# A change to a kernel

A Trainium2 kernel in Tile. Each change is traced through the code before it is run; then its result is given, and at the end why.

## The inputs

From the reference program:

~~~python
D_MODEL = 1024
BATCH = 1
SEQ = 512
DEPTH = 2
CHUNK = 64
N_MIXERS = 2
N_MAMBA = (DEPTH + 1) // 2
N_RWKV = DEPTH // 2
N_VRES = max(N_RWKV - 1, 0)
D_FF = 2816
FFN_HALF = 0.5
NORM_EPS = 1e-6
N_NORMS = 6
M_EXPAND = 2
M_D_INNER = M_EXPAND * D_MODEL
M_HEADDIM = 64
M_HEADS = M_D_INNER // M_HEADDIM
M_GROUPS = 8
M_HPG = M_HEADS // M_GROUPS
M_D_STATE = 128
M_D_CONV = 4
M_CONV_DIM = M_D_INNER + 2 * M_GROUPS * M_D_STATE
M_D_IN_PROJ = M_D_INNER + M_CONV_DIM + M_HEADS
M_DT_MIN = 0.001
M_DT_MAX = 0.1
M_NORM_EPS = 1e-5
R_HEAD = 64
R_HEADS = D_MODEL // R_HEAD
R_DECAY_LORA = 64
R_AAA_LORA = 64
R_MV_LORA = 32
R_GATE_LORA = 128
R_N_SHIFT = 6
R_LNX_EPS = 64e-5
R_L2_EPS = 1e-12
kernel_name = "hybrid_mamba2_rwkv7_macaron_sandwich"
_first_inputs = setup_inputs
_narrow_inputs = setup_inputs
~~~

The reference program's inputs, by name, type and shape:

~~~text
x: float32 [1, 512, 1024]
norms: float32 [2, 6, 1024]
ffn_w_in: float32 [2, 2, 1024, 5632]
ffn_w_out: float32 [2, 2, 2816, 1024]
m_in_proj: float32 [1, 1024, 6176]
m_conv_w: float32 [1, 4, 4096]
m_conv_b: float32 [1, 4096]
m_dt_bias: float32 [1, 32]
m_A_log: float32 [1, 32]
m_D: float32 [1, 32]
m_norm_w: float32 [1, 2048]
m_out_proj: float32 [1, 2048, 1024]
r_mix: float32 [1, 6, 1024]
r_w_rkv: float32 [1, 3, 1024, 1024]
r_w_o: float32 [1, 1024, 1024]
r_w0: float32 [1, 1024]
r_w1: float32 [1, 1024, 64]
r_w2: float32 [1, 64, 1024]
r_a0: float32 [1, 1024]
r_a1: float32 [1, 1024, 64]
r_a2: float32 [1, 64, 1024]
r_v0: float32 [0, 1024]
r_v1: float32 [0, 1024, 32]
r_v2: float32 [0, 32, 1024]
r_g1: float32 [1, 1024, 128]
r_g2: float32 [1, 128, 1024]
r_k_k: float32 [1, 1024]
r_k_a: float32 [1, 1024]
r_r_k: float32 [1, 16, 64]
r_lnx_w: float32 [1, 1024]
r_lnx_b: float32 [1, 1024]
~~~

## The kernel

This version passes the check below. Parts that the changes do not touch are left out, as marked.

~~~python
# ... lines 1 to 4 stand in the diff
import concourse.tile as tile
from concourse import mybir
from concourse.bass_utils import run_bass_kernel_spmd
F32 = mybir.dt.float32
F32R = mybir.dt.float32r
I32 = mybir.dt.int32
AF = mybir.ActivationFunctionType
ALU = mybir.AluOpType
PSUM = bass.MemoryType.PSUM
DRAM = bass.MemoryType.DRAM
P = 128
T = 512
HT = 256
HALF = (slice(0, 256), slice(256, 512))
SLAB = 1024
D = 1024
KD = D // P
# ... lines 22 to 33 left out
V_AL = V_DT + 1
V_MIX = V_AL + 32
V_W0 = V_MIX + 48
V_A0 = V_W0 + 8
V_KK = V_A0 + 8
V_KA = V_KK + 8
# ... lines 40 to 42 left out
V_END = V_LB + 8
# ... lines 44 to 46 left out
R_END = 1536
NP = 8
DECAY = float(np.exp(-0.5))
REPS = 64e-5
class Stream:
    def __init__(self, nc, raw, split, aps, ahead=6, split_ahead=4):
# ... lines 53 to 58 stand in the diff
        while len(self.loaded) < min(upto + 1, self.limit):
            ap = self.aps[len(self.loaded)]
            n = ap.shape[-1]
            t = self.raw.tile([P, SLAB], F32, tag="raw", name=f"raw{len(self.loaded)}")
            self.nc.sync.dma_start(t[:, :n], ap)
            self.loaded.append((t, n))
    def _split(self, upto):
        while len(self.parts) < min(upto + 1, self.limit):
            i = len(self.parts)
            self._load(i)
            t, n = self.loaded[i]
# ... lines 70 to 76 stand in the diff
    def resume(self):
        self.limit = len(self.aps)
        self._load(self.pos + 3)
    def get(self):
        i = self.pos
        self.pos += 1
        self._load(i + self.ahead)
        self._split(i + self.split_ahead)
        return self.parts[i]
class Stage:
    TAIL = 4
    def __init__(self, t, gi, scale):
        self.t, self.nc, self.gi, self.scale = t, t.nc, gi, scale
    def slabs(self):
        raise NotImplementedError
    def pre_x(self, hf, k):
        t, sl = self.t, HALF[hf]
        if hf == 0:
# ... lines 95 to 97 left out
            self.x.append((t.slot("xh", F32R), t.slot("xl", F32R)))
        g = t.vec[:, self.gi * 8 + k: self.gi * 8 + k + 1]
        xh, xl = self.x[k]
        self.nc.scalar.mul(xh[:, sl], t.h[k][:, sl], g)
        t.stt(xl[:, sl], t.h[k][:, sl], g, xh[:, sl].bitcast(F32), ALU.mult, ALU.subtract)
    def pre_rs(self, hf):
        self.nc.scalar.copy(self.rs[:, HALF[hf]], self.t.h_rstd(HALF[hf]))
    def head(self, hf):
        pass
    def body(self, nxt):
        raise NotImplementedError
class Trunk:
    def __init__(self, ctx, tc, ins, out, plan=("ffn0", "mamba", "ffn1", "ffn2", "rwkv", "ffn3")):
        nc = self.nc = tc.nc
        self.tc, self.ins = tc, ins
        self.const = ctx.enter_context(tc.tile_pool(name="const", bufs=1))
        self.small = ctx.enter_context(tc.tile_pool(name="small", bufs=4))
        self.ps = ctx.enter_context(tc.tile_pool(name="ps", bufs=8, space=PSUM))
        self.dram = ctx.enter_context(tc.tile_pool(name="dram", bufs=1, space=DRAM))
        raw = ctx.enter_context(tc.tile_pool(name="raw", bufs=4))
        split = ctx.enter_context(tc.tile_pool(name="split", bufs=8))
# ... lines 119 to 122 left out
        self.stream = Stream(nc, raw, split, [ap for s in stages for ap in s.slabs()])
        self.h = [self.slot("h") for _ in range(KD)]
        x = ins["x"].rearrange("p (k t) -> p k t", k=KD)
        self.vec = self.const.tile([P, V_END], F32, tag="vec", name="vec")
        self.cst = self.const.tile([P, C_END], F32, tag="cst", name="cst")
        nc.scalar.dma_start(self.vec, ins["vec"])
        for hf in range(2):
# ... lines 130 to 136 left out
        for hf in range(2):
# ... lines 138 to 141 left out
        for i, st in enumerate(stages):
            st.body(stages[i + 1] if i + 1 < len(stages) else Output(self, out))
    def slot(self, name, dtype=F32):
        return self.slots.tile([P, T], dtype, tag="s", name=name)
    def bank(self, name):
        return self.ps.tile([P, T], F32, tag="ps", name=name)
    def mm(self, out, lhsT, rhs, start, stop=True):
        self.nc.tensor.matmul(out, lhsT, rhs, start=start, stop=stop, skip_group_check=True)
    def mm3(self, out, w, x, start, stop):
        self.mm(out, w[0], x[0], start, False)
        self.mm(out, w[0], x[1], False, False)
        self.mm(out, w[1], x[0], False, stop)
    def parts(self, t):
        hh, hl = self.slot("hh", F32R), self.slot("hl", F32R)
# ... lines 156 to 158 left out
    def tt(self, out, a, b, op, eng=None):
        (eng or self.nc.vector).tensor_tensor(out=out, in0=a, in1=b, op=op)
    def stt(self, out, a, s, b, op0, op1):
        self.nc.vector.scalar_tensor_tensor(out=out, in0=a, scalar=s, in1=b, op0=op0, op1=op1)
# ... lines 163 to 175 left out
    def rows(self, acc, rb, ssq, nb, mean, eps):
# ... lines 177 to 184 left out
        for b in range(nb):
            self.mm(rb[:, b * P:(b + 1) * P], r[:, b:b + 1].broadcast_to([P, P]), self.ident, start=(b == 0))
        return rb
    def new_rs(self):
        self.rs_bank = self.bank("rs_bank")
    def h_rstd(self, sl, fast=False):
        nc = self.nc
        sqs = []
        for k in range(KD):
            s2 = self.slot("sq")[:, :HT]
            nc.scalar.square(s2, self.h[k][:, sl])
            if k % 2 if fast and k < 6 else k and not fast:
                self.tt(sqs[-1], sqs[-1], s2, ALU.add, nc.gpsimd)
            else:
                sqs.append(s2)
        b = self.rs_bank
        return self.rows(b[:, :8], b[:, HT:], sqs, 2, 1.0 / D, EPS)
    def post_norm(self, hf, acc, gi, scale, nxt):
        nc = self.nc
        sl = HALF[hf]
        tg = [self.slot("tg") for _ in range(4)]
        sq = self.slot("sq")
        for mp in range(4):
            a = acc[mp]
            if mp == 0:
                nc.scalar.square(sq, a)
            else:
                s2 = self.slot("sq2")
                nc.scalar.square(s2, a)
                self.tt(sq, sq, s2, ALU.add, nc.vector if mp == 3 else nc.gpsimd)
            for j in range(2):
                k = 2 * mp + j
                nc.vector.tensor_scalar(out=tg[mp][:, j * HT:(j + 1) * HT], in0=a[:, j * HT:(j + 1) * HT],
                                        scalar1=self.vec[:, gi * 8 + k: gi * 8 + k + 1], scalar2=None, op0=ALU.mult)
        if hf == 0:
            self.new_rs()
        b = self.rs_bank
        rb = self.rows(b[:, :8], b[:, HT:], [sq[:, :HT], sq[:, HT:]], 2, 1.0 / D / scale ** 2, EPS / scale ** 2)
        for k in range(KD):
            t = tg[k // 2][:, (k % 2) * HT:(k % 2 + 1) * HT]
# ... lines 225 to 233 stand in the diff
            self.mm3(o, [a[:, ms] for a in w], [a[:, HALF[hf]] for a in x], k == 0 and m % 2 == 0, k == nk - 1)
        for k in range(nk - tail):
            w = self.stream.get()
            x = get(k)
# ... lines 238 to 249 stand in the diff
            nxt.pre_rs(hf)
    def proj(self, outs, x, t0, n, m=P, step=P, first=True):
        for k in range(KD):
            for o, w, c in outs:
                self.mm3(o, [a[:, c + k * step: c + k * step + m] for a in w], [a[:, t0:t0 + n] for a in x[k]],
                         first and k == 0, k == KD - 1)
class Output(Stage):
    def __init__(self, t, out):
        self.t, self.nc = t, t.nc
        self.o = out.rearrange("p (k t) -> p k t", k=KD)
    def pre_x(self, hf, k):
        (self.nc.sync if k % 2 else self.nc.scalar).dma_start(self.o[:, k, HALF[hf]], self.t.h[k][:, HALF[hf]])
    def pre_rs(self, hf):
        pass
class Ffn(Stage):
    HEAD = 2
    def slabs(self):
        f = {0: 0, 4: 1, 6: 2, 10: 3}[self.gi]
        return [self.t.ins["win"][f, j] for j in range(2 * KF)] + [self.t.ins["wout"][f, j] for j in range(KF)]
    def head(self, hf):
        t = self.t
        if hf == 0:
            self.hw = [t.stream.get() for _ in range(2 * self.HEAD)]
            self.hb, self.hid = [], {}
        banks = [t.bank("head") for _ in range(self.HEAD)]
        for k in range(KD):
            for j in range(self.HEAD):
                for i in range(2):
                    ms = slice(k * P, (k + 1) * P)
                    t.mm3(banks[j][:, HALF[i]], [a[:, ms] for a in self.hw[2 * j + i]],
                          [a[:, HALF[hf]] for a in self.x[k]], k == 0 and i == 0, k == KD - 1)
        self.hb.append(banks)
    def gate(self, j, sl, n, gu):
# ... lines 283 to 286 left out
        t.tt(g, gu[0], self.rs[:, sl], ALU.mult)
# ... lines 288 to 292 left out
        for hf in range(2):
# ... lines 294 to 303 left out
class Mamba(Stage):
    def slabs(self):
        ins = self.t.ins
# ... lines 307 to 326 left out
        nc.scalar.activation(e, e, AF.Exp, scale=-1.0)
# ... lines 328 to 337 left out
    def body(self, nxt):
        t, nc = self.t, self.nc
        vec, rs = t.vec, self.rs
# ... lines 341 to 366 left out
        pr = t.bank("acumr")
        for c in range(4):
            t.mm(pr[:MH, c * P:(c + 1) * P], da[:, c * MH:(c + 1) * MH], t.tri, c == 0)
        ar = t.slot("ar")
# ... lines 371 to 384 left out
        def project(g):
            res = []
            for s in range(3):
                if g == 0 and s == 0:
                    raws = raw0
                else:
                    raws = []
                    for i in range(2):
                        o = t.bank("pj")
                        t.proj([(o, t.stream.get(), 0)], self.x, 0, T)
                        r = t.slot("raw")
                        t.tt(r, o, rs, ALU.mult)
                        raws.append(r)
                        if i == 0:
                            yield None
                for i, r in enumerate(raws):
                    if s == 0:
                        res.append(conv(r, 16 + 8 * i + g))
                    elif s == 1:
                        res.append(conv(r, 2 * g + i))
                    else:
                        nc.scalar.activation(r, r, AF.Silu)
                        res.append(r)
                yield None
            yield res
        def ssd(g, Bf, Cf, x0, x1, z0, z1):
            heads = range(4 * g, 4 * g + 4)
            hs = slice(4 * g, 4 * g + 4)
            rows, erows = [], []
# ... lines 414 to 457 left out
            st = []
# ... lines 459 to 470 left out
            ys, sqs = [], []
            for q, (xf, zf) in enumerate(((x0, z0), (x1, z1))):
                py = t.bank("y")
                for c in range(4):
                    for part in range(2):
                        if part and not c:
                            continue
                        for hh in range(2):
                            hl = 2 * q + hh
# ... lines 480 to 483 left out
                            else:
                                t.mm(o, st[c - 1][:, hl * 64:hl * 64 + 64], erows[hl][:, c * P:(c + 1) * P], False)
                y = t.slot("y")
                t.stt(y, xf, vec[:, V_D + 2 * g + q: V_D + 2 * g + q + 1], py, ALU.mult, ALU.add)
                t.tt(y, y, zf, ALU.mult, nc.gpsimd)
                s2 = t.slot("sq")
                nc.scalar.square(s2, y)
                ys.append(y)
                sqs.append(s2)
                yield
            t.tt(sqs[0], sqs[0], sqs[1], ALU.add, nc.gpsimd)
            yield
            rb = t.rows(t.bank("g_acc"), t.bank("g_rb"), [sqs[0]], 4, 1.0 / 256, MEPS)
            for q in range(2):
                nw = vec[:, V_NW + 2 * g + q: V_NW + 2 * g + q + 1]
                t.stt(ys[q], ys[q], nw, rb, ALU.mult, ALU.mult)
                nc.sync.dma_start(yn_d[2 * g + q], ys[q])
            yield
        prev = None
        for g in range(MG + 1):
            cur = None
            if g < MG:
                for cur in project(g):
                    if prev is not None:
                        next(prev, None)
            if prev is not None:
                for _ in prev:
                    pass
            prev = ssd(g, *cur) if cur is not None else None
        def get(k):
            y = t.slot("yn")
            nc.sync.dma_start(y, yn_d[k])
            return t.parts(y)
        t.out_phase(get, 2 * MG, self.gi + 1, self.scale, nxt)
class Rwkv(Stage):
    HEAD = 4
    TAIL = 6
    def slabs(self):
# ... lines 522 to 555 stand in the diff
        if hf == 0:
            self.hw = [t.stream.get() for _ in range(self.HEAD)]
            self.om = t.small.tile([P, 48], F32, tag="om", name="om", bufs=1)
# ... lines 559 to 570 stand in the diff
        vec = t.vec
        ps = lambda i, v: vec[:, v + i: v + i + 1]
        ls = lambda z, c: z[:, c * 64:(c + 1) * 64]
        h_d = t.dram.tile([KD, P, T], F32, tag="rh", name="rh")
        k_d = t.dram.tile([NP, P, T], F32, tag="rk", name="rk")
        gd = t.dram.tile([P, 4, NP, P], F32, tag="rgd", name="rgd")
# ... lines 577 to 581 left out
        for j in range(3):
            z = t.slot("rc")
            nc.sync.dma_start(z, t.ins["rcst"][:, j * T:(j + 1) * T])
            rc.append(z)
        for k in range(KD):
            nc.sync.dma_start(h_d[k], t.h[k])
        scan_mask = rc[0]
        m_ab, m_g = rc[1][:, 0:P], rc[1][:, P:P + 256]
        bones, cmat, sel = rc[2][:, 0:P], rc[2][:, P:2 * P], rc[2][:, 2 * P:2 * P + 2]
        sm = lambda nm, n: t.small.tile([P, n], F32, tag=nm, name=nm, bufs=1)
        hka, ka1, hwa = sm("hka", 8), sm("ka1", 8), sm("hwa", 16)
        nc.vector.tensor_scalar(out=hka, in0=vec[:, V_KA:V_KA + 8], scalar1=0.5, scalar2=None, op0=ALU.mult)
        nc.vector.tensor_scalar(out=ka1, in0=hka, scalar1=-1.0, scalar2=1.0, op0=ALU.mult, op1=ALU.add)
        nc.vector.tensor_scalar(out=hwa, in0=vec[:, V_W0:V_W0 + 16], scalar1=0.5, scalar2=None, op0=ALU.mult)
# ... lines 596 to 602 stand in the diff
                t.mm(acc[:, c:c + 2], sq[:, b * P:(b + 1) * P], sel, first and b == 0)
        def head_rows(out, r, j, nb):
            for b in range(nb):
                for h in range(2):
                    c = 2 * (nb * j + b) + h
                    t.mm(out[h * 64:h * 64 + 64, b * P:(b + 1) * P], r[:, c:c + 1].broadcast_to([P, 64]),
                         t.ident, b == 0)
            return out
        def key_out(i, bank):
            k, sq = t.slot("k"), t.slot("sq")
            nc.scalar.copy(k, bank)
            nc.scalar.activation(sq, bank, AF.Square, scale=ps(i, V_KK))
            nc.sync.dma_start(k_d[i], k)
            return sq
        def project(x):
# ... lines 618 to 642 stand in the diff
        wah = t.parts(hid)
# ... lines 644 to 649 stand in the diff
            z = t.stream.split.tile([P, SLAB], F32, tag=tag, name="abd")
            nc.gpsimd.memset(z, 0.0)
            abd.append(z)
        def lora2(rows, i):
            o = t.bank("lora2")
            t.mm3(o, [a[rows, i * P:(i + 1) * P] for a in w2a2], [a[rows, :] for a in wah], True, True)
            return o
        c8 = lambda z: z.rearrange("p (c t) -> p c t", c=8)
        qs = lambda z: z.rearrange("p (q s t) -> p q s t", q=4, s=2)
        near = lambda z: z.rearrange("p (q s t) -> p q s t", q=4, s=4)[:, :, 1:3, :]
        far = lambda z: z.rearrange("p (q s t) -> p q s t", q=4, s=4)[:, :, ::3, :]
        st, ks = {}, {}
# ... lines 662 to 685 stand in the diff
            nc.vector.tensor_scalar(out=a4[:, :, :, 0:1], in0=k4[:, :, :, 0:1], scalar1=-1.0, scalar2=None, op0=ALU.mult)
            b5 = abd[i % 2].rearrange("p (q s h t) -> p q s h t", q=4, s=2, h=2)
# ... lines 688 to 710 stand in the diff
            nc.sync.dma_start(gd[:, :, i, :], c4(gs))
        def invert():
            am = [t.slot("am") for _ in range(4)]
            gsrc = gd.rearrange("(c b s) q i (h t) -> c b (q i h) s t", c=2, b=2, h=2)
            for c2 in range(2):
                for bb in range(2):
# ... lines 717 to 719 left out
            tm = [t.stream.raw.tile([P, 32, 32], F32, tag="raw", name="tm") for _ in range(2)]
# ... lines 721 to 726 left out
            yield
            for s in range(1, 31):
                n = 31 - s
                for b in range(2):
                    t3 = tp[:, b, :s * n].rearrange("p (r t) -> p r t", r=s)
                    arow = am[2 * b + s // 16][:, (s % 16) * 32 + s + 1:(s % 16) * 32 + 32]
                    t.tt(t3, tm[b][:, 0:s, s:s + 1].broadcast_to([P, s, n]),
                         arow.unsqueeze(1).broadcast_to([P, s, n]), ALU.mult)
                    t.tt(tm[b][:, 0:s, s + 1:], tm[b][:, 0:s, s + 1:], t3, ALU.add)
                yield
            for b in range(2):
                nc.sync.dma_start(td[:, b], tm[b])
            rt = [t.slot("rt") for _ in range(2)]
            for j in range(2):
                nc.vector.tensor_copy(rt[j].rearrange("p (t s) -> p t s", t=16),
# ... lines 742 to 778 stand in the diff
        arb, tz = [], []
        for b in range(2):
            z2 = [t.stream.raw.tile([P, SLAB], F32, tag="raw", name="arb") for _ in range(2)]
            for z in z2:
                nc.gpsimd.memset(z, 0.0)
            arb.append([z2[j // 2][:, (j % 2) * T:(j % 2 + 1) * T] for j in range(4)])
            tz.append([t.slot("tz") for _ in range(2)])
            for z in tz[-1]:
                nc.gpsimd.memset(z, 0.0)
        sb = [t.slot("S") for _ in range(2)]
        for z in sb:
            nc.gpsimd.memset(z, 0.0)
        ys = [t.slot("y") for _ in range(NP)]
# ... lines 792 to 795 left out
        def load(cq, gq):
            un = units[cq, gq] = {"ar": [], "bk": []}
            for j in range(2):
                for nm, src in (("ar", ard), ("bk", bkd)):
                    z = t.slot(nm)
                    nc.sync.dma_start(z.rearrange("p (i x) -> p i x", i=2), src[cq, gq, :, 2 * j:2 * j + 2, :])
                    un[nm].append(z)
            for il in range(4):
                for h in range(2):
                    hp = slice(64 * h, 64 * h + 64)
                    nc.sync.dma_start(arb[gq][il][hp].rearrange("p (c h t) -> p c h t", c=2, h=2)[:, :, h, :],
                                      ard[cq, gq, hp, il, :].rearrange("p (c t) -> p c t", c=2))
        def prep(cq, gq):
            un = units[cq, gq]
            ar, bk, bd, tzz = un["ar"], un.pop("bk"), arb[gq], tz[gq]
            un["tz"] = tzz
            r11 = t.slot("r11")
            for c2 in range(2):
                ha = 1 - c2
                for bb in range(2):
                    dst = tzz[c2][ha * 64 + bb * 32:ha * 64 + bb * 32 + 32].rearrange("p (j t) -> p j t", j=8)
                    nc.sync.dma_start(dst[:, :, bb * 32:bb * 32 + 32],
                                      tsrc[c2, cq, gq * 4:gq * 4 + 4, :, bb].rearrange("i h s t -> s (i h) t"))
                nc.sync.dma_start(r11[ha * 64:ha * 64 + 32, :256].rearrange("p (j t) -> p j t", j=8),
                                  rsrc[c2, cq, gq * 4:gq * 4 + 4].rearrange("i h s t -> s (i h) t"))
            gs = []
            g4 = [t.stream.split.tile([P, SLAB], F32, tag="whi" if gq else "wlo", name="G") for _ in range(2)]
            for il in range(4):
                pm = t.bank("gram2")
                for c2 in range(2):
                    t.mm(pm[:, c2 * 256:(c2 + 1) * 256], part(bk, il)[:, c2 * P:(c2 + 1) * P],
                         bd[il][:, c2 * 256:(c2 + 1) * 256], c2 == 0)
                g = g4[il // 2][:, (il % 2) * T:(il % 2 + 1) * T]
                v = lambda z: z.rearrange("p (c h x) -> p c h x", c=2, h=2)
                t.tt(v(g), v(pm), m_g.rearrange("p (c x) -> p c x", c=2).unsqueeze(2).broadcast_to([P, 2, 2, P]), ALU.mult)
                gs.append(g)
                yield
            un["G"] = gs
            sav = [t.slot("sav") for _ in range(2)]
            pv = t.bank("vT")
            for il in range(4):
                for c2 in range(2):
                    t.mm(pv[c2 * 64:c2 * 64 + 64, il * P:(il + 1) * P], ls(vs[4 * gq + il], 2 * cq + c2), cmat, il == 0)
            for c2 in range(2):
                hv, ha = slice(c2 * 64, c2 * 64 + 64), slice(64 - c2 * 64, P - c2 * 64)
# ... lines 841 to 847 stand in the diff
                v = lambda z: z.rearrange("p (i c x) -> p i c x", i=2, c=2)
                i0 = 4 * gq + 2 * j
                t.tt(v(z), v(bk[j]), epc[:, i0:i0 + 2, 2 * cq:2 * cq + 2].unsqueeze(3).broadcast_to([P, 2, 2, P]),
                     ALU.mult, nc.gpsimd)
                bh.append(z)
            rk = t.slot("rk")
            for il in range(4):
                i = 4 * gq + il
                rv = rk[:, il * P:(il + 1) * P]
                for c2 in range(2):
                    o = 192 * c2
                    t.stt(rv[:, c2 * 64:c2 * 64 + 64], part(ar, il)[:, o:o + 64], ps(i, V_RK), part(bk, il)[:, o:o + 64],
                          ALU.mult, ALU.mult)
            yield
            pz = t.bank("Z")
            for c2 in range(2):
                r0 = (1 - c2) * 64
                for j in range(8):
                    g0 = c2 * 256 + (j % 2) * P + (1 - c2) * 64 + 32
                    t.mm(pz[r0 + 32:r0 + 64, j * 32:(j + 1) * 32], gs[j // 2][r0:r0 + 32, g0:g0 + 32],
                         r11[r0:r0 + 32, j * 32:(j + 1) * 32], j == 0)
            z = t.slot("z")
            for c2 in range(2):
                r0 = (1 - c2) * 64
                nc.scalar.copy(z[r0 + 32:r0 + 64, :256], pz[r0 + 32:r0 + 64, :256])
            yield
            bt = []
            for c2 in range(2):
                pb = t.bank("bT")
# ... lines 877 to 879 left out
                nc.scalar.copy(b, pb)
                bt.append(b)
                yield
            un["bt"] = bt
            pt = t.bank("T12")
            for c2 in range(2):
                r0 = (1 - c2) * 64
                for j in range(8):
                    t.mm(pt[r0:r0 + 32, j * 32:(j + 1) * 32], z[r0 + 32:r0 + 64, j * 32:(j + 1) * 32],
# ... lines 889 to 892 left out
                                      pt[r0:r0 + 32, :256].rearrange("p (j t) -> p j t", j=8))
            yield
            po = t.bank("bonus")
            t.mm(po, bones, rk, True)
            for il in range(4):
                vt = vs[4 * gq + il][:, cq * P:(cq + 1) * P]
# ... lines 899 to 905 stand in the diff
            v3 = lambda z: z.rearrange("p (i x) -> p i x", i=4)
            hcol = lambda j: slice(j * 64, j * 64 + 64)
            for c2 in range(2):
                n = 2 * cq + c2
                ha, hr = slice(64 - c2 * 64, P - c2 * 64), slice(c2 * 64, c2 * 64 + 64)
                gcol = lambda j, k: slice(c2 * 256 + (j % 2) * P + k * 64, c2 * 256 + (j % 2) * P + k * 64 + 64)
                sav = un["sav"][c2]
                xy = t.bank("xy")
                for il in range(4):
                    a = un["ar"][il // 2][:, (il % 2) * 256 + c2 * P:(il % 2) * 256 + (c2 + 1) * P]
                    t.mm(xy[:, il * P:(il + 1) * P], a, s[:, il * P:(il + 1) * P], il == 0)
                sd = t.slot("sd")
                t.tt(v3(sd), v3(s), epc[:, 4 * gq:4 * gq + 4, n].unsqueeze(2).broadcast_to([P, 4, P]), ALU.mult, nc.gpsimd)
                for j in range(8):
                    t.mm(xy[ha, hcol(j)], gs[j // 2][:, gcol(j, 1 - c2)], sav[:, hcol(j)], False)
                xs = t.slot("xs")
                nc.scalar.copy(xs, xy)
                yield
                psa = t.bank("sa")
                for j in range(8):
                    t.mm(psa[ha, hcol(j)], un["tz"][c2][:, hcol(j)], xs[:, hcol(j)], j == 0)
                nc.vector.tensor_copy(sav[ha], psa[ha])
                yield
                pss = t.bank("sp")
                for il in range(4):
                    cs = slice(il * P, (il + 1) * P)
                    t.mm(pss[:, cs], un["bt"][c2][:, cs], sav[:, cs], il == 0)
                for h in range(2):
                    q = lambda z: v3(z)[h * 64:h * 64 + 64, :, h * 64:h * 64 + 64]
                    t.tt(q(s), q(sd), q(pss), ALU.add)
                yield
                for j in range(8):
                    t.mm(xy[hr, hcol(j)], gs[j // 2][:, gcol(j, c2)], sav[:, hcol(j)], False)
                nc.scalar.copy(yt[hr], xy[hr])
                yield
            py = t.bank("yT")
            for il in range(4):
                nc.tensor.transpose(py[:, il * P:(il + 1) * P], yt[:, il * P:(il + 1) * P], ident)
            for il in range(4):
                nc.vector.tensor_copy(ys[4 * gq + il][:, cq * P:(cq + 1) * P], py[:, il * P:(il + 1) * P])
# ... lines 946 to 951 stand in the diff
            for gq in range(2):
                for il in range(4):
                    i = 4 * gq + il
                    sq = t.slot("sq")[:, :HT]
                    nc.scalar.square(sq, ys[i][:, sl])
                    col_sums(acc, i, sq, 2, i == 0)
                    if il % 2:
                        yield
            ms, r = (t.small.tile([P, 32], F32, tag=nm, name=nm) for nm in ("ms", "rr"))
            nc.vector.tensor_scalar(out=ms, in0=acc[:, :32], scalar1=1.0 / 64, scalar2=REPS, op0=ALU.mult, op1=ALU.add)
            t.rsqrt(r, ms)
            yield
            for i in range(NP):
                y = ys[i][:, sl]
                b = t.bank("fin")
                t.mm3(b[:, :HT], [a[:, i * P:(i + 1) * P] for a in g2], [a[:, sl] for a in gh], True, True)
                t.tt(y, y, head_rows(b[:, HT:], r, i, 2), ALU.mult)
# ... lines 969 to 1004 stand in the diff
    a["x"] = f("x")[0].T.reshape(KD, P, T).transpose(1, 0, 2).reshape(P, KD * T)
    a["win"] = f("ffn_w_in").reshape(4, KD, P, 2, KF, P).transpose(0, 4, 3, 2, 1, 5).reshape(4, 2 * KF, P, KD * P)
    a["wout"] = f("ffn_w_out").reshape(4, KF, P, D)
    w = f("m_in_proj")[0]
    a["mdt"] = w[:, 6144:].reshape(KD, P, MH).transpose(1, 0, 2).reshape(P, KD * MH)
    tiles = w[:, :6144].reshape(KD, P, 48, P).transpose(2, 1, 0, 3)
# ... lines 1011 to 1013 left out
    a["min"] = tiles[order].reshape(48, P, KD * P)
    a["mout"] = f("m_out_proj")[0].reshape(16, P, D)
    col = lambda v, n: v.reshape(n, P).T
    dtb = np.zeros((P, 1), np.float32)
    dtb[:MH, 0] = f("m_dt_bias")[0]
    a["vec"] = np.concatenate([
        f("norms").reshape(12, KD, P).transpose(2, 0, 1).reshape(P, 96),
# ... lines 1021 to 1026 left out
        f("r_mix")[0].reshape(6, KD, P).transpose(2, 0, 1).reshape(P, 48),
        *[col(f(n)[0].reshape(-1), 8) for n in ("r_w0", "r_a0", "r_k_k", "r_k_a", "r_r_k", "r_lnx_w", "r_lnx_b")],
    ], axis=1)
    sl = lambda v: v.reshape(KD, P, -1).transpose(1, 0, 2).reshape(P, -1)
    z = np.zeros((D, 64), np.float32)
    a["rl1"] = np.stack([sl(np.concatenate(v, axis=1)) for v in ((f("r_w1")[0], z), (z, f("r_a1")[0]), (f("r_g1")[0],))])
    a["rl2"] = np.stack([np.concatenate([f("r_w2")[0], f("r_a2")[0]], axis=0), f("r_g2")[0]])
    w = f("r_w_rkv")[0][[1, 0, 2]]
    a["rkrv"] = w.reshape(3, KD, P, 8, P).transpose(0, 3, 2, 1, 4).reshape(24, P, KD * P)
    a["rwo"] = f("r_w_o")[0].reshape(8, P, D)
# ... lines 1037 to 1040 left out
    c[:, R_SCAN:R_SCAN + T] = one(np.arange(T) % 64 != 0)
# ... lines 1042 to 1048 left out
        np.eye(P, dtype=np.float32), np.ones((P, P), np.float32), np.triu(np.ones((P, P), np.float32)),
    ], axis=1)
    return {k: np.ascontiguousarray(v) for k, v in a.items()}
def kernel(**inputs):
    nc = bacc.Bacc("TRN2", target_bir_lowering=False, num_devices=1)
    arrays = layouts(inputs)
    ins = {k: nc.dram_tensor(f"in_{k}_dram", v.shape, mybir.dt.from_np(v.dtype), kind="ExternalInput").ap()
# ... lines 1056 to 1062 left out
~~~

## The check

Each version is built for the chip and then run in the instruction-level simulator with its race detector on. The run must end, and the outputs must be finite and agree with the reference within bounds. A version can fail by a data race, a semaphore race, a deadlock, NaN or inf, wrong values, a read of memory that it has not written, or a refusal by the build. The simulator fills memory that was never written with NaN and refuses most reads of bytes that still belong to an earlier tile. Tile gives a tile its slot at its first write; tiles of one tag take their slots in the order in which the code first writes them, while other ready work may be reordered; a deadlock over slots is found when the kernel is built. The race detector takes semaphore waits and drains, with what follows from them, as order. Queue order serves between TensorE's matmuls and transposes, except in the row-tile case below; on another engine it does not order a compute instruction's write after an earlier compute instruction's read, whatever the distance. It also counts as data races, when nothing orders them, two engines on one PSUM bank and 32-partition quadrant, reads included; two matmuls from different row tiles of one tiling mode into one bank and quadrant; and two Pool instructions in which different Q7 cores both read or both write the same 16 partitions, the cores being counted from each operand's start partition. A wait on an engine's compute instruction covers its earlier compute instructions. Most reads of SBUF or PSUM bytes last written under another tensor's name are refused, padding included.

## Change 1, to the kernel above

~~~diff
--- before.py
+++ after.py
@@ -1,4 +1,5 @@
 from contextlib import ExitStack
+from itertools import chain
 import numpy as np
 import concourse.bass as bass
 import concourse.bacc as bacc
@@ -53,6 +54,7 @@
         self.nc, self.raw, self.split, self.aps = nc, raw, split, aps
         self.loaded, self.parts = [], []
         self.pos = 0
+        self.lo_eng = nc.vector
         self.ahead, self.split_ahead = ahead, split_ahead
         self.limit = len(aps)
     def _load(self, upto):
@@ -70,7 +72,7 @@
             hi = self.split.tile([P, SLAB], F32R, tag="whi", name=f"whi{i}")
             lo = self.split.tile([P, SLAB], F32R, tag="wlo", name=f"wlo{i}")
             self.nc.scalar.copy(hi[:, :n], t[:, :n])
-            self.nc.vector.tensor_tensor(out=lo[:, :n], in0=t[:, :n], in1=hi[:, :n].bitcast(F32), op=ALU.subtract)
+            self.lo_eng.tensor_tensor(out=lo[:, :n], in0=t[:, :n], in1=hi[:, :n].bitcast(F32), op=ALU.subtract)
             self.parts.append((hi, lo))
     def pause_after(self, n):
         self.limit = self.pos + n
@@ -225,9 +227,9 @@
             self.tt(t, t, rb, ALU.mult)
             self.tt(self.h[k][:, sl], self.h[k][:, sl], t, ALU.add, nc.vector if k == 0 else nc.gpsimd)
             nxt.pre_x(hf, k)
-    def out_phase(self, get, nk, gi, scale, nxt, tail=0):
+    def out_phase(self, get, nk, gi, scale, nxt, tail=0, side=None):
         tail = tail or nxt.TAIL
-        acc = [[self.bank(f"acc{hf}{mp}") for mp in range(4)] for hf in range(2)]
+        acc = [[self.bank(f"acc{hf}{mp}") for mp in range(4)] for hf in range(1 if side else 2)]
         def mm(hf, m, k, w, x):
             o = acc[hf][m // 2][:, (m % 2) * HT:(m % 2 + 1) * HT]
             ms = slice(m * P, (m + 1) * P)
@@ -238,12 +240,24 @@
             for m in range(KD):
                 for hf in range(2):
                     mm(hf, m, k, w, x)
-        ws = [self.stream.get() for _ in range(tail)]
-        xs = [get(k) for k in range(nk - tail, nk)]
+        ws, xs = [], []
         for hf in range(2):
-            steps = [(m, i) for m in range(KD) for i in range(tail)]
-            for m, i in sorted(steps, key=lambda s: s[1]) if tail == nk and hf == 0 else steps:
-                mm(hf, m, nk - tail + i, ws[i], xs[i])
+            if hf == 0:
+                for k in range(nk - tail, nk):
+                    ws.append(self.stream.get())
+                    xs.append(get(k))
+                    if side:
+                        for m in range(KD):
+                            mm(hf, m, k, ws[-1], xs[-1])
+                            next(side, None)
+            if side and hf == 0:
+                for _ in side:
+                    pass
+                acc.append([self.bank(f"acc1{mp}") for mp in range(4)])
+            else:
+                for m in range(KD):
+                    for i in range(tail):
+                        mm(hf, m, nk - tail + i, ws[i], xs[i])
             self.post_norm(hf, acc[hf], gi, scale, nxt)
         for hf in range(2):
             nxt.head(hf)
@@ -522,34 +536,28 @@
         ins = self.t.ins
         k, r, v = ([ins["rkrv"][8 * m + j] for j in range(8)] for m in range(3))
         (w1, a1, g1), (w2a2, g2) = ([ins[n][j] for j in range(c)] for n, c in (("rl1", 3), ("rl2", 2)))
-        return k[:6] + [w1] + k[6:] + [a1, w2a2] + r + v[:1] + [g1] + v[1:] + [g2] + [ins["rwo"][j] for j in range(8)]
+        return k[:6] + [w1] + k[6:] + [a1, w2a2] + r + v[:5] + [g1] + v[5:] + [g2] + [ins["rwo"][j] for j in range(8)]
     def pre_x(self, hf, k):
         pass
     def pre_rs(self, hf):
         pass
-    def mix1(self, i, k, sl, hh, hl):
-        t, u = self.t, self.u[k]
-        c = i * 8 + k
+    def mix(self, i, sl, xs, ks=range(KD)):
+        t, prev = self.t, None
         a, b = max(sl.start, 1), sl.stop
-        m = t.slot("xm")
-        self.nc.scalar.mul(m[:, sl], u[:, sl], self.om[:, c:c + 1])
-        t.stt(m[:, a:b], u[:, a - 1:b - 1], t.vec[:, V_MIX + c:V_MIX + c + 1], m[:, a:b], ALU.mult, ALU.add)
-        self.nc.scalar.copy(hh[:, sl], m[:, sl])
-        t.tt(hl[:, sl], m[:, sl], hh[:, sl].bitcast(F32), ALU.subtract, self.nc.gpsimd if k % 2 else self.nc.vector)
-    def pair(self):
-        return self.t.slot("xmh", F32R), self.t.slot("xml", F32R)
-    def mixed(self, i, ks=range(KD)):
-        res = []
+        def split(k, m, x):
+            self.nc.scalar.copy(x[0][:, sl], m[:, sl])
+            t.tt(x[1][:, sl], m[:, sl], x[0][:, sl].bitcast(F32), ALU.subtract, self.nc.gpsimd if k % 2 else self.nc.vector)
         for k in ks:
-            res.append(self.pair())
-            self.mix1(i, k, slice(0, T), *res[-1])
-        return res
-    def low(self, out, i, first, last):
-        t, w = self.t, self.t.stream.get()
-        for k in range(KD):
-            x = self.pair()
-            self.mix1(i, k, slice(0, T), *x)
-            t.mm3(out, [a[:, k * P:(k + 1) * P] for a in w], x, first and k == 0, last and k == KD - 1)
+            c, u, m = i * 8 + k, self.u[k], t.slot("xm")
+            if len(xs) <= k:
+                xs.append((t.slot("xmh", F32R), t.slot("xml", F32R)))
+            self.nc.scalar.mul(m[:, sl], u[:, sl], self.om[:, c:c + 1])
+            t.stt(m[:, a:b], u[:, a - 1:b - 1], t.vec[:, V_MIX + c:V_MIX + c + 1], m[:, a:b], ALU.mult, ALU.add)
+            if prev:
+                split(*prev)
+            prev = k, m, xs[k]
+            yield
+        split(*prev)
     def head(self, hf):
         t = self.t
         t0, sl = hf * HT, HALF[hf]
@@ -559,12 +567,14 @@
             self.nc.vector.tensor_scalar(out=self.om, in0=t.vec[:, V_MIX:V_MIX + 48], scalar1=-1.0, scalar2=1.0,
                                          op0=ALU.mult, op1=ALU.add)
             self.u = [t.slot("u") for _ in range(KD)]
-            self.xk = [self.pair() for _ in range(KD)]
+            self.xk = []
             self.pk = [t.bank("pk") for _ in range(self.HEAD)]
         rb = t.h_rstd(sl, True)
+        mx = self.mix(2, sl, self.xk)
         for k in range(KD):
             t.stt(self.u[k][:, sl], t.h[k][:, sl], t.vec[:, self.gi * 8 + k: self.gi * 8 + k + 1], rb, ALU.mult, ALU.mult)
-            self.mix1(2, k, sl, *self.xk[k])
+            next(mx)
+        next(mx, None)
         t.proj([(o[:, sl], w, 0) for o, w in zip(self.pk, self.hw)], self.xk, t0, HT, first=hf == 0)
     def body(self, nxt):
         t, nc = self.t, self.nc
@@ -596,7 +606,7 @@
         epc = t.small.tile([P, NP, 8], F32, tag="epc", name="epc", bufs=1)
         kss = sm("kss", 64)
         t.stream.split_ahead = 3
-        t.stream.pause_after(24)
+        t.stream.pause_after(25)
         def col_sums(acc, j, sq, nb, first):
             for b in range(nb):
                 c = 2 * (nb * j + b)
@@ -618,25 +628,30 @@
             o = t.bank("pj")
             t.proj([(o, t.stream.get(), 0)], x, 0, T)
             return o
-        sqs = [key_out(i, self.pk[i]) for i in range(4)]
-        o = project(self.xk)
-        sqs.append(key_out(4, o))
+        def low(out, x, first, last):
+            w = t.stream.get()
+            for k in range(KD):
+                t.mm3(out, [a[:, k * P:(k + 1) * P] for a in w], x[k], first and k == 0, last and k == KD - 1)
+        xw, xa, x, xv, xg = [], [], [], [], []
+        allt = slice(0, T)
+        mx = chain(self.mix(1, allt, xw), self.mix(4, allt, xa), self.mix(0, allt, x))
+        def step(g, n=1):
+            for _ in range(n):
+                next(g, None)
+        sqs = {i: key_out(i, self.pk[i]) for i in range(4)}
         kacc = t.bank("kacc")
-        for i in range(4):
-            col_sums(kacc, i, sqs[i], 4, i == 0)
-        o = project(self.xk)
-        sqs.append(key_out(5, o))
         pw = t.bank("lora")
-        self.low(pw, 1, True, False)
-        o = project(self.xk)
-        sqs.append(key_out(6, o))
-        for i in (4, 5):
-            col_sums(kacc, i, sqs[i], 4, False)
-        o = project(self.xk)
-        sqs.append(key_out(7, o))
-        self.low(pw, 4, False, True)
-        for i in (6, 7):
-            col_sums(kacc, i, sqs[i], 4, False)
+        for i in range(4, 8):
+            o = project(self.xk)
+            for j in list(sqs):
+                col_sums(kacc, j, sqs.pop(j), 4, j == 0)
+            step(mx, 5)
+            sqs[i] = key_out(i, o)
+            if i == 5:
+                low(pw, xw, True, False)
+        col_sums(kacc, 7, sqs.pop(7), 4, False)
+        low(pw, xa, False, True)
+        step(mx, 4)
         hid = t.slot("lh")
         nc.scalar.activation(hid[0:64], pw[0:64], AF.Tanh)
         nc.scalar.copy(hid[64:P], pw[64:P])
@@ -644,6 +659,7 @@
         nc.vector.tensor_scalar(out=kss, in0=kacc[:, :64], scalar1=1e-24, scalar2=None, op0=ALU.max)
         kr_n = sm("krn", 64)
         t.rsqrt(kr_n, kss)
+        step(mx, 9)
         w2a2 = t.stream.get()
         abd = []
         for tag in ("whi", "wlo"):
@@ -662,24 +678,28 @@
         def load_k(i):
             ks[i] = t.slot("k")
             nc.sync.dma_start(ks[i], k_d[i])
+        def rates(i):
+            lw, la = lora2(slice(0, 64), i), lora2(slice(64, P), i)
+            st[i] = [t.slot("sg"), t.slot("al"), t.slot("ep"), head_rows(t.bank("hrow"), kr_n, i, 4)]
+            sg, al = st[i][:2]
+            nc.scalar.activation(sg, lw, AF.Tanh, scale=0.5, bias=hwa[:, i:i + 1])
+            nc.scalar.activation(al, la, AF.Tanh, scale=0.5, bias=hwa[:, 8 + i:9 + i])
         def decay(i):
-            sg, al = t.slot("sg"), t.slot("al")
-            nc.scalar.activation(sg, lora2(slice(0, 64), i), AF.Tanh, scale=0.5, bias=hwa[:, i:i + 1])
-            nc.scalar.activation(al, lora2(slice(64, P), i), AF.Tanh, scale=0.5, bias=hwa[:, 8 + i:9 + i])
+            sg, al, e, _ = st[i]
             nc.vector.tensor_scalar(out=sg, in0=sg, scalar1=1.0, scalar2=None, op0=ALU.add)
             nc.vector.tensor_tensor_scan(out=sg, data0=scan_mask, data1=sg, initial=0.0, op0=ALU.mult, op1=ALU.add)
-            e = t.slot("ep")
             nc.scalar.activation(e, sg, AF.Exp, scale=-0.5 * DECAY)
             nc.scalar.activation(sg, sg, AF.Exp, scale=0.5 * DECAY)
-            nc.vector.tensor_copy(epc[:, i, :], c8(e)[:, :, 63])
-            st[i] = al, e, sg
-        def operands(i, pr):
-            al, e, en = st.pop(i)
+        def operands(i):
+            en, al, e, rows = st.pop(i)
             k = ks.pop(i)
             ar = t.stream.split.tile([P, SLAB], F32, tag="whi", name="ars")
             bk = t.stream.split.tile([P, SLAB], F32, tag="wlo", name="bks")
-            kr = t.slot("kr")
-            t.stt(kr, k, ps(i, V_KK), head_rows(t.bank("hrow"), kr_n, i, 4), ALU.mult, ALU.mult)
+            kr, m = t.slot("kr"), t.slot("m")
+            nc.scalar.activation(m, al, AF.Identity, scale=hka[:, i:i + 1], bias=ka1[:, i:i + 1])
+            t.stt(kr, k, ps(i, V_KK), rows, ALU.mult, ALU.mult)
+            t.tt(m, m, k, ALU.mult, nc.gpsimd)
+            t.tt(far(bk), qs(m), qs(en), ALU.mult, nc.gpsimd)
             a4, k4, e4 = near(ar), qs(kr), qs(e)
             for s in range(2):
                 t.stt(a4[:, :, s, 1:], k4[:, :, s, 1:], -1.0, e4[:, :, s, :63], ALU.mult, ALU.mult)
@@ -688,23 +708,24 @@
             for h in range(2):
                 hp = slice(h * 64, h * 64 + 64)
                 nc.scalar.copy(b5[hp, :, :, h, :], a4[hp])
-            m = t.slot("m")
-            nc.vector.tensor_scalar(out=m, in0=al, scalar1=hka[:, i:i + 1], scalar2=ka1[:, i:i + 1], op0=ALU.mult, op1=ALU.add)
             t.stt(al, al, 1.0, kr, ALU.add, ALU.mult)
             for s in range(2):
                 t.stt(near(bk)[:, :, s], qs(al)[:, :, s], 0.5, qs(en)[:, :, s], ALU.mult, ALU.mult)
-            t.tt(far(ar), qs(pr), e4, ALU.mult)
-            t.tt(m, m, k, ALU.mult, nc.gpsimd)
-            t.tt(far(bk), qs(m), qs(en), ALU.mult, nc.gpsimd)
+            nc.vector.tensor_copy(epc[:, i, :], c8(e)[:, :, 63])
+            st[i] = ar, bk, e
+        def finish_ops(i, pr):
+            ar, bk, e = st[i]
+            t.tt(far(ar), qs(pr), qs(e), ALU.mult)
             for d, z in ((ard, ar), (bkd, bk)):
                 nc.sync.dma_start(d[:, i // 4, :, i % 4, :].transpose([1, 0, 2]), z.rearrange("p (q x) -> p q x", q=4))
-            st[i] = bk
         def gram(i):
-            bk, bd = st.pop(i), abd[i % 2]
+            bk, bd = st.pop(i)[1], abd[i % 2]
             pm = t.bank("gram")
             for c in range(8):
                 c2, cq = c % 2, c // 2
                 t.mm(pm[c2 * 64:c2 * 64 + 64, cq * P:(cq + 1) * P], near(bk)[:, cq, c2, :], bd[:, c * P:(c + 1) * P], cq == 0)
+            return pm
+        def keep(i, pm):
             gs = t.slot("gs")
             c4 = lambda z: z.rearrange("p (c t) -> p c t", c=4)
             t.tt(c4(gs), c4(pm), m_ab.unsqueeze(1).broadcast_to([P, 4, P]), ALU.mult)
@@ -742,37 +763,43 @@
                                       tm[0][:, :, j * 16:(j + 1) * 16].transpose([0, 2, 1]))
                 nc.sync.dma_start(rd[:, j * 16:(j + 1) * 16, :], rt[j].rearrange("p (t s) -> p t s", t=16))
             yield
-        x, xv, vs, pr = self.mixed(0), [], [], {}
-        inv = None
+        vs, pr = [], None
+        inv = iter(())
+        mx = chain(self.mix(3, allt, xv), self.mix(5, allt, xg))
         load_k(0)
         for n in range(2 * NP):
             if n + 1 < NP:
                 load_k(n + 1)
-            if 0 <= n - 1 < NP:
-                operands(n - 1, pr.pop(n - 1))
-            if n == NP + 1:
+            if n < NP:
+                rates(n)
+            if 1 <= n <= NP:
+                operands(n - 1)
+                finish_ops(n - 1, pr)
+            if n < NP:
+                decay(n)
+            t.stream.lo_eng = nc.gpsimd if NP - 2 <= n < 2 * NP - 1 else nc.vector
+            o = project(x if n < NP else xv)
+            if 1 <= n <= NP:
+                pm = gram(n - 1)
+            if n >= 3:
+                step(mx, 2)
+            if 1 <= n <= NP:
+                keep(n - 1, pm)
+            if n == NP:
                 inv = invert()
             if n < NP:
-                decay(n)
-            if n >= 5 and len(xv) < KD:
-                xv += self.mixed(3, range(2 * n - 10, 2 * n - 8))
-            o = project(x if n < NP else xv)
-            if 0 <= n - 1 < NP:
-                gram(n - 1)
-            if n < NP:
-                pr[n] = o
+                pr = o
             else:
+                step(inv, 5)
                 v = t.slot("v")
                 nc.scalar.copy(v, o)
                 vs.append(v)
-            if n == NP:
+            if n == 2 * NP - 4:
                 pg = t.bank("lorag")
-                self.low(pg, 5, True, True)
+                low(pg, xg, True, True)
                 hid = t.slot("lg")
                 nc.scalar.activation(hid, pg, AF.Sigmoid)
                 gh = t.parts(hid)
-            for _ in range(6 if inv else 0):
-                next(inv, None)
         for _ in inv:
             pass
         ident = t.ident
@@ -841,7 +868,6 @@
                 nc.scalar.copy(sav[c2][hv], pv[hv])
                 nc.gpsimd.memset(sav[c2][ha], 0.0)
             un["sav"] = sav
-            yield
             bh = []
             for j in range(2):
                 z = t.slot("bh")
@@ -899,7 +925,7 @@
                 t.tt(vt, vt, po[:, il * P:(il + 1) * P], ALU.mult)
             un["y"] = t.slot("yt")
             yield
-        def chain(cq, gq):
+        def advance(cq, gq):
             un = units[cq, gq]
             s = sb[gq]
             gs, yt = un["G"], un["y"]
@@ -946,6 +972,7 @@
             del units[cq, gq]
             yield
         xo = []
+        g2 = t.stream.get()
         def finish(hf):
             sl = HALF[hf]
             acc = t.bank("vacc")
@@ -969,36 +996,42 @@
                 nc.vector.tensor_scalar(out=y, in0=y, scalar1=ps(i, V_LW), scalar2=ps(i, V_LB), op0=ALU.mult, op1=ALU.add)
                 t.tt(y, y, vs[i][:, sl], ALU.add, nc.gpsimd)
                 t.tt(y, y, b[:, :HT], ALU.mult)
-                if hf == 0:
-                    xo.append(self.pair())
-                nc.scalar.copy(xo[i][0][:, sl], y)
-                t.tt(xo[i][1][:, sl], y, xo[i][0][:, sl].bitcast(F32), ALU.subtract)
+                if hf:
+                    split(i, sl)
                 yield
+        def split(i, sl):
+            nc.scalar.copy(xo[i][0][:, sl], ys[i][:, sl])
+            t.tt(xo[i][1][:, sl], ys[i][:, sl], xo[i][0][:, sl].bitcast(F32), ALU.subtract)
         us = [(cq, gq) for cq in range(4) for gq in range(2)]
         load(*us[0])
         load(*us[1])
         for _ in prep(*us[0]):
             pass
-        for j, u in enumerate(us):
+        fin = finish(0)
+        for j in range(NP - 1):
             if j + 2 < NP:
                 load(*us[j + 2])
-            if j + 1 < NP:
-                side = prep(*us[j + 1])
-            else:
-                t.stream.resume()
-                g2 = t.stream.get()
-                side = finish(0)
-            for _ in chain(*u):
+            side = prep(*us[j + 1])
+            for _ in advance(*us[j]):
                 next(side, None)
+                if j >= 4:
+                    next(fin, None)
             for _ in side:
                 pass
-        for _ in finish(1):
+        t.stream.resume()
+        for _ in fin:
             pass
-        for k in range(KD):
-            t.h[k] = t.slot("h")
-            nc.sync.dma_start(t.h[k], h_d[k])
-        t.stream.split_ahead = 4
-        t.out_phase(lambda k: xo[k], KD, self.gi + 1, self.scale, nxt, tail=KD)
+        for i in range(NP):
+            xo.append((t.slot("xmh", F32R), t.slot("xml", F32R)))
+            split(i, HALF[0])
+        def last():
+            yield from advance(*us[-1])
+            yield from finish(1)
+            for k in range(KD):
+                t.h[k] = t.slot("h")
+                nc.sync.dma_start(t.h[k], h_d[k])
+            t.stream.split_ahead = 4
+        t.out_phase(lambda k: xo[k], KD, self.gi + 1, self.scale, nxt, tail=KD, side=last())
 def layouts(inputs):
     f = lambda n: np.asarray(inputs[n])
     a = {}
~~~

### Trace

1. Hunks in order.
- Import of `chain`; `Stream.lo_eng`, an engine choice for the `wlo` subtract.
- `out_phase`: `side` generator, `acc[1]` created late, `ws`/`xs` fetched inside the loop.
- `slabs`: `g1` moves behind `v[:5]`. `mix` replaces `mix1`, `pair`, `mixed`, `low`; `head` drives it.
- `pause_after(25)`; the key phase interleaves `mx`; `kacc` sums come from a dict.
- `rates`, `decay`, `operands`, `finish_ops`, `gram`, `keep` are re-cut; `m` moves to ScalarE, `far(bk)` to Pool.
- The 2*NP loop reordered; `invert` starts at n=8.
- `prep` loses a yield; `chain` becomes `advance`; `g2` is fetched early.
- `finish(0)` runs beside units 4 to 6; unit 7 and `finish(1)` run inside `out_phase`.

2. Does the stream order match the gets? Slab indices: k0-5 are 0-5, w1 6, k6-7 7-8, a1 9, w2a2 10, r 11-18, v0-4 19-23, g1 24, v5-7 25-27, g2 28. `head` takes 0-3. The loop takes 4; 5 then w1; 7; 8; then a1 and w2a2. n=0..7 takes 11-18, n=8..12 takes 19-23, `low` at n=12 takes 24, n=13..15 takes 25-27, `g2` takes 28. The limit is 4+25=29, so index 28 is loadable. Every get meets its slab.

3. Are mixed operands complete before use? One `mix` yields 8 times and its last split runs on the ninth `next`. `mx` receives 5 steps per i: at i=5 there are 10, so `xw` is complete at step 9. After i=7 there are 20, and `xa` is complete at 17. Then 4 and 9 more make 33; `x` finishes at step 25, before n=0. In the second chain, n=3..7 gives 10 steps, so `xv` is complete at 9, before n=8. Through n=12 there are 20 steps; `xg` is complete at 17, before `low`. In `head`, 8 nexts plus one finish each half; the second half reads column 255 of `u`, written by half 0. All are written under their own names.

4. `kacc`: i=4 sums j=0..3, with `j == 0` giving a start only at j=0, b=0. Later keys 4..7 fall in clear columns and overwrite, as the Trainium skill's PSUM page states for bits cleared over the bank. Key 7 is added after the loop. Banks: 4 pk, kacc, lora, pj make 7, and pk ends at `key_out`.

5. The main loop at n=3. `rates(3)` sets st[3] to four tiles; `operands(2)` pops four and stores three; `finish_ops(2, pr)` reads the bank of n=2; `decay(3)` reads st[3]; `gram(2)` pops three and `keep(2)` writes `gd`. At n=0 `pr` is unused; at n=8 `finish_ops(7, pr)` meets the bank from n=7. Live banks peak near pr, hrow(2), lw, la, hrow(3), which is 5; later pj and gram join after pr and hrow(2) end. No ninth bank is needed.

6. Operand legality. `m` is ScalarE `Identity` with [P,1] scale `hka` and bias `ka1`, so m = al*hka + ka1, the old value. `al` is overwritten afterwards, and Tile tracks that write after read. The Pool products use `m`, `k`, `en`, `bk`, all SBUF at partition 0; the banks `rows` and `pr` stay on VectorE. `lo_eng` on Pool reads SBUF raw and hi only, and it returns to VectorE at n=15. No Pool operand sits in PSUM, which the skill's PSUM page forbids. The `epc` copy precedes every `epc` reader in `prep`.

7. Does `invert` read `gd` too early? `keep(7)` runs at n=8 before `inv = invert()`. Its 5 steps per n for n=8..15 give 40, and a drain follows. Raw slots: the get of index 19 loads to 25 and splits to 22, so 23, 24, 25 are unsplit beside two `tm`, five for four. Split 23 comes with a later get, but depends on no `tm`, and ready work may pass. That circle is open.

8. Slots of tag "s": is the live total dangerous? The pool's count is in left-out lines. Near n=6: x 16, xv 16, u 8, rc 3, wah 2, about 9 temporaries, about 54. The key phase reaches about 50, the scan about 51. The total available cannot be formed, so no fault is shown here, only a residual risk.

9. `finish(0)` beside units 4 to 6. It reads and rewrites ys columns 0:256, which are cq 0 and 1, units 0..3, done before j=4. `vs` columns 0:256 were last scaled in `prep` of units 0..3. Meanwhile `advance` writes columns 256 upward. `finish` has 8*8/4=16 yields in the sum part.

10. Correction to step 9: the sum loop covers 8 values of i and yields at odd il, so 4 yields; then 1, then 8, total 13. `advance` yields 9, so 27 nexts are offered and the rest is drained. `vacc` is one held bank with one start at i=0; `advance` and `prep` together hold about 4 more.

11. The tail. xo half 0 is split from finished ys before `out_phase`. At k=0 the `mm` reads half 0 only; `finish(1)` writes half 1 of the same tiles. Is hf 1 early? Its matmuls come after `for _ in side` drains and after `post_norm(0)`. `t.h` is reloaded in `last()` before `post_norm` reads it. The start flag at k=0, even m clears the bank once; odd m finds clear bits. This holds in both k-outer and m-outer orders.

12. Banks in the tail: acc0 4, plus xy with sa or sp, then yT; later vacc and fin. At most 7. `acc[1]` gets slots only at first write, after `post_norm(0)` has read acc0 and written `rs_bank`. No circle.

13. `whi` slots, 8. At k=0: g2 1, G of unit 7 2, ws0-3 4, total 7. After 8 side steps both c2 rounds have read G, so k=1 stands at 6. At k=2: g2 plus ws0-5, 7. The side's 23rd step, during k=2, ends g2; k=3 holds ws0-7, 8. From k=4 the next stage's slabs queue behind ws0, whose release needs hf 1 matmuls; those need xo half 1, acc1 banks and ws, none of them the blocked splits. The wait resolves.

14. Raw slots at `resume`: arb holds all 4, last read in `prep` of unit 7, drained at j=6 before the resume. Loads wait on finished work only. Names: `chain` no longer collides, since the generator is `advance`; the local `split` does not touch `t.stream.split`.

15. Non-side callers: with `side=None` hf 0 fetches all `ws`, `xs`, then takes the m-outer branch, the same sums. Mamba's gets stay in slab order.

16. Forecast: no fault follows from the printed lines. The riskiest new access is half 0 of xo read while unit 7 and `finish(1)` still run; it is closed by `split(i, HALF[0])` before `out_phase` and by disjoint halves. The remaining risk is the unseen slot count in step 8.

Verdict before the run: it passes the check (chance of passing: 80 in 100).

### Result

The version passed the check.

## Why change 1 passed

A near version read memory that it had not written, or went out of bounds:

~~~text
RuntimeError: Attempt to read data for sbuf tensor xmh_15774 (id: 2075) accessed memory that's potentially conflicting with
  - xmh_14907 (line 147, 
~~~

From that version to this one:

~~~diff
--- before.py
+++ after.py
@@ -782,5 +782,5 @@
             if 1 <= n <= NP:
                 pm = gram(n - 1)
-            if n >= 4:
+            if n >= 3:
                 step(mx, 2)
             if 1 <= n <= NP:
~~~

The place nearest to breaking is the point where `xv` is first used. `mix` delays each split by one trip: `if prev: split(*prev)`, and the pair for k=7 is written only by the closing `split(*prev)`. That runs on the ninth `next`, after all eight yields.

At n=8, `project(x if n < NP else xv)` stands before that trip's `step(mx, 2)`. Only the steps of n=3 to 7 count: five trips, ten nexts, so the ninth has written `xv[7]`.

With `if n >= 4:` there are four trips and eight nexts. `xs.append` has already created the eighth `xmh`/`xml` pair, but nothing has written it when the matmuls read it. The message names a read of one `xmh` tile that conflicts with an earlier `xmh`. This fits `xv[7]`, likely the pair, since the ids do not name k.

`xg` is not the victim. Even from n=4, eighteen nexts come before `low(pg, xg, True, True)` at n=12, and seventeen suffice.

The deciding rule is the check's: most reads of bytes that still belong to an earlier tile are refused, and these matmuls' read of `xmh` is one of them. The count comes from the code. Tile orders a read after writes already traced, and here the write is traced later.

On a chip. No chip run of this version is shown, and a pass in the simulator leaves that open.

The trace in hindsight. Step 3 decided it: "n=3..7 gives 10 steps, so `xv` is complete at 9, before n=8".

- Step 1, "`far(bk)` to Pool": the diff only moves that line; the old `t.tt(far(bk), qs(m), qs(en), ALU.mult, nc.gpsimd)` was on Pool already.
- Step 9, "8*8/4=16 yields": the sum part has 4, as step 10 corrects.
- Step 10, "the rest is drained": `finish(0)` yields 13 times and is offered 27 nexts, so nothing is left to drain.
- Step 13, "The side's 23rd step, during k=2, ends g2": the last read of `g2` is in step 22 (9 + 4 + 1 + 8), still during k=2.

Step 16 names the `xo` halves as riskiest and passes over the margin of one next in step 3. The build's success settles the raw-slot circle left open in step 7 and the space doubt of step 8, which rested on a left-out pool size.

To carry over. When a generator that delays its last write by one step is advanced in slices, count the nexts issued before the first full use of its output, including the extra one that runs the code after the last yield, and note whether that trip's step stands before or after the use.
